# A change to a kernel

A Trainium2 kernel in Tile. Each change is traced through the code before it is run; then its result is given, and at the end why.

## The inputs

From the reference program:

~~~python
D_MODEL = 1024
BATCH = 1
SEQ = 512
DEPTH = 1
GRID_W = 64
CTX_LEN = 256
N_MIXERS = 4
EPS = 1e-6
N_MOD = 6
FNET_GROUPS = 4
FNET_GROUP_DIM = D_MODEL // FNET_GROUPS
NA_HEADS = 16
NA_HEAD_DIM = D_MODEL // NA_HEADS
NA_WIN_ROWS = 8
NA_WIN_COLS = 16
SG_CHUNK = 128
SG_GROUPS = 4
SG_DIM = D_MODEL
SG_GROUP_DIM = SG_DIM // SG_GROUPS
ATT_HEADS = 16
ATT_KV_HEADS = 4
ATT_GROUP = ATT_HEADS // ATT_KV_HEADS
ATT_HEAD_DIM = D_MODEL // ATT_HEADS
ATT_Q_BLOCK = 128
ROPE_THETA = 10000.0
FFN_DIM = 2816
FFN_CONV = 3
MIX_WIDTH = D_MODEL
RWKV_WIDTH = MIX_WIDTH // 2
POOL_WIDTH = MIX_WIDTH - RWKV_WIDTH
HEAD_SIZE = 64
N_HEADS = RWKV_WIDTH // HEAD_SIZE
D_DECAY_LORA = max(32, int(round(1.8 * RWKV_WIDTH ** 0.5 / 32)) * 32)
D_AAA_LORA = max(32, int(round(1.8 * RWKV_WIDTH ** 0.5 / 32)) * 32)
D_GATE_LORA = max(32, int(round(0.6 * RWKV_WIDTH ** 0.8 / 32)) * 32)
POOL_WINDOWS = (2, 4, 8, 16)
N_POOL_GROUPS = len(POOL_WINDOWS)
RWKV_COLS = sum(SPLIT_SIZES[:6])
def setup_inputs(seed=0):
    out = dict(first_inputs(seed))
    for name, value in second_inputs(seed + 1).items():
        if name != "x":
            out[name + "_2"] = value
    return out
def setup_inputs(seed=0):
    import zlib
    import numpy as np
    out = dict(_drawn_inputs(seed))
    spreads = {}
    factors = {'b_mod': 4.217,
     'g_norm_mix': 8.0,
     'g_norm_ffn': 7.515,
     'b_ffn_conv': 38.191,
     'w_lora_up_2': 7.835,
     'a0_2': 4.908,
     'ln_b_2': 8.0,
     'k_k_2': 3.08}
    for name, (base, spread) in spreads.items():
        noise = np.random.default_rng([zlib.crc32(name.encode()), seed]).standard_normal(out[name].shape)
        drawn = base * np.exp(spread * noise) if base else spread * noise
        out[name] = jnp.asarray(drawn.astype(out[name].dtype))
    for name, factor in factors.items():
        out[name] = (out[name] * factor).astype(out[name].dtype)
    return out
~~~

## The kernel

This version passes the check below.

~~~python
import math
import numpy as np
import concourse.bass as bass
import concourse.tile as tile
from concourse import mybir
F32 = mybir.dt.float32
F32R = mybir.dt.float32r
F16 = mybir.dt.float16
AF = mybir.ActivationFunctionType
ALU = mybir.AluOpType
MULT, ADD, SUB = ALU.mult, ALU.add, ALU.subtract
P = 128
S = 512
D = 1024
KD = D // P
FF = 2816
NF = FF // P
THIRDS = ((0, 8), (8, 15), (15, 22))
NPAIR = 4
NCH = S // P
C0 = math.exp(-0.5)
FSCALE = 1.0 / math.sqrt(512.0 * 256.0)
_VEC = [
    ("c", 8), ("b_mod", 48), ("g_mix", 8), ("g_ffn", 8), ("cw0", 22), ("cw1", 22), ("cw2", 22), ("cb", 22),
    ("g_final", 8), ("n1", 8), ("nm", 8), ("n2", 8), ("nf", 8),
    ("mu_g0", 1), ("mu_g1", 1), ("mu_r", 4), ("mu_k", 4), ("mu_v", 4),
    ("w0", 4), ("a0", 4), ("k_k", 4), ("k_a", 4), ("r_k", 4), ("ln_w", 4), ("ln_b", 4), ("pool_scale", 4),
    ("eps", 1), ("gneps", 1), ("sgn", 1),
]
_OFF = {}
_n = 0
for _name, _w in _VEC:
    _OFF[_name] = (_n, _w)
    _n += _w
NV = _n
def _cols(v):
    return np.ascontiguousarray(np.reshape(v, (-1, P)).T)
def _blocks(w):
    k, m = w.shape
    return np.ascontiguousarray(w.reshape(k // P, P, m // P, P).transpose(2, 1, 0, 3)).reshape(m // P, P, k)
def _consts():
    f = np.float32
    l = np.arange(256)[:, None].astype(np.float64)
    kc = np.concatenate([np.arange(0, 257, 2), np.arange(1, 256, 2)])[None, :]
    ks = np.concatenate([np.arange(2, 256, 2), np.arange(1, 256, 2)])[None, :]
    cl = np.cos(2 * np.pi * l * kc / 512) * FSCALE
    sl = np.sin(2 * np.pi * l * ks / 512) * FSCALE
    d = np.arange(256)
    cd = np.cos(2 * np.pi * np.outer(d, d) / 256)
    sd = np.sin(2 * np.pi * np.outer(d, d) / 256)
    lmat = np.concatenate([cl, sl, cd, sd], axis=1).astype(f).reshape(2, P, 1024)
    i = np.arange(P)
    ident = np.eye(P)
    blk = (i[:, None] // 64 == i[None, :] // 64).astype(np.float64)
    strict = (i[:, None] < i[None, :]).astype(np.float64)
    incl = (i[:, None] <= i[None, :]).astype(np.float64)
    cnt = np.zeros((P, 64))
    for gi, win in enumerate((2, 4, 8, 16)):
        cnt[:, gi * 16:(gi + 1) * 16] = 1.0 / np.minimum(np.arange(1, 17), win)
    c32 = np.concatenate([ident, blk, strict, incl, cnt], axis=1).astype(f)
    m = []
    for lev in range(7):
        b = 1 << lev
        t, s = i[:, None], i[None, :]
        m.append(-((t // (2 * b) == s // (2 * b)) & ((t // b) % 2 == 1) & ((s // b) % 2 == 0)).astype(np.float64))
    m[0] = m[0].T
    c16 = np.concatenate(m + [ident], axis=1).astype(np.float16)
    return lmat, c32, c16
_VP = np.concatenate([np.r_[j * P + 64:j * P + P, j * P:j * P + 64] for j in range(NPAIR)])
def _layout(inp):
    a = {k: np.asarray(v) for k, v in inp.items()}
    f = np.float32
    x = a["x"][0]
    out = {}
    out["xT"] = np.ascontiguousarray(x.T).reshape(KD, P, S)
    rev = np.concatenate([[256], np.arange(511, 256, -1)])
    out["xab"] = np.concatenate([x[0:256].reshape(2, P, D), x[rev].reshape(2, P, D)], axis=0)
    mp = np.concatenate([np.r_[o1:o1 + 512, o0:o0 + 512] for o1, o0 in
                         ((1024, 0), (1536, 512), (2048, 2560), (4096, 4608), (3072, 3584), (5120, 5632))])
    out["w_mod"] = np.ascontiguousarray(a["w_mod"][0][:, mp].reshape(KD, P, 6, D).transpose(2, 0, 1, 3))
    def glu(g, u):
        return np.ascontiguousarray(np.stack([_blocks(g), _blocks(u)], axis=1))
    up = a["w_ffn_up"][0]
    out["gu0"] = glu(up[:, :FF], up[:, FF:])
    out["dn0"] = _blocks(a["w_ffn_down"][0])
    out["gu1"] = glu(a["ffn1_w_gate_2"][0], a["ffn1_w_up_2"][0])
    out["dn1"] = _blocks(a["ffn1_w_down_2"][0])
    out["gu2"] = glu(a["ffn2_w_gate_2"][0], a["ffn2_w_up_2"][0])
    out["dn2"] = _blocks(a["ffn2_w_down_2"][0])
    out["fnet"] = _blocks(a["w_fnet_out"][0])
    wo = a["w_out_2"][0]
    out["wout"] = _blocks(np.concatenate([wo[:512][_VP], wo[512:]], axis=0))
    w = a["w_in_2"][0]
    wv = w[:, 1024:1536][:, _VP]
    z64, z32 = np.zeros((D, 64), f), np.zeros((D, 32), f)
    parts = [w[:, 1536:1600], z64, w[:, 1600:1696], z32]
    for j in range(NPAIR):
        for b in (w[:, 512:1024], w[:, 0:512], wv):
            parts.append(b[:, j * P:(j + 1) * P])
    parts.append(w[:, 1696:2208])
    out["win"] = _blocks(np.concatenate(parts, axis=1))
    sm = np.zeros((P, 1536), f)
    sm[0:32, 0:512] = a["w_lora_up_2"][0]
    sm[32:64, 512:1024] = a["a_lora_up_2"][0]
    sm[0:96, 1024:1536] = a["g_lora_up_2"][0][:, _VP]
    out["small"] = sm
    out["wpool"] = np.ascontiguousarray(a["w_pool_2"][0].transpose(1, 0, 2)).reshape(P, 512)
    vec = np.zeros((P, NV), f)
    def put(name, v):
        o, n = _OFF[name]
        vec[:, o:o + n] = _cols(v)
    put("c", a["c"][0])
    put("b_mod", a["b_mod"][0][mp])
    put("g_mix", a["g_norm_mix"][0])
    put("g_ffn", a["g_norm_ffn"][0])
    for t in range(3):
        put("cw%d" % t, a["w_ffn_conv"][0, t])
    put("cb", a["b_ffn_conv"][0])
    put("g_final", a["g_final"])
    put("n1", a["ffn1_norm_2"][0])
    put("nm", a["mix_norm_2"][0])
    put("n2", a["ffn2_norm_2"][0])
    put("nf", a["final_norm_2"])
    mu = a["mu_shift_2"][0]
    z = np.zeros(64, f)
    put("mu_g0", np.concatenate([mu[1536:1600], z]))
    put("mu_g1", np.concatenate([mu[1600:1696], z[:32]]))
    put("mu_r", mu[0:512])
    put("mu_k", mu[512:1024])
    put("mu_v", mu[1024:1536][_VP])
    for n in ("w0", "a0", "k_k", "k_a", "r_k", "pool_scale"):
        put(n, a[n + "_2"][0].reshape(-1))
    for n in ("ln_w", "ln_b"):
        put(n, a[n + "_2"][0][_VP])
    put("eps", np.full(P, 1e-6, f))
    put("gneps", np.full(P, 64e-5, f))
    sg = np.ones(P, f)
    sg[0] = -1.0
    put("sgn", sg)
    out["vec"] = vec
    out["lmat"], out["c32"], out["c16"] = _consts()
    return out
def _build(nc, tc, A, outT, tap=None):
    PSUM = bass.MemoryType.PSUM
    V, SC, G, PE = nc.vector, nc.scalar, nc.gpsimd, nc.tensor
    if tap is None:
        def tap(name, ap):
            pass
    def tt(out, a, b, op, eng=V):
        eng.tensor_tensor(out=out, in0=a, in1=b, op=op)
    def stt(out, a, s, b, op0, op1):
        V.scalar_tensor_tensor(out=out, in0=a, scalar=s, in1=b, op0=op0, op1=op1)
    def act(out, a, func, scale=1.0, bias=0.0):
        SC.activation(out=out, in_=a, func=func, scale=scale, bias=bias)
    def pool(name, bufs=1, space=None):
        cm = tc.tile_pool(name=name, bufs=bufs) if space is None else tc.tile_pool(name=name, bufs=bufs, space=space)
        return cm, cm.__enter__()
    pp_cm, pp = pool("pp")
    wp_cm, wp = pool("wp", 3)
    vec = pp.tile([P, NV], F32, name="vec")
    nc.sync.dma_start(out=vec, in_=A["vec"])
    def vc(name, j=0, n=1):
        o, w = _OFF[name]
        return vec[:, o + j:o + j + n]
    h = [pp.tile([P, S], F32, name=f"h{k}") for k in range(KD)]
    xh = [pp.tile([P, S], F32R, name=f"xh{k}") for k in range(KD)]
    xl = [pp.tile([P, S], F32R, name=f"xl{k}") for k in range(KD)]
    ones = pp.tile([P, P], F32, name="ones")
    V.memset(ones, 1.0)
    R1 = pp.tile([P, S], F32, name="R1")
    st_acc = pp.tile([P, S], F32, name="st_acc")
    st_last = pp.tile([P, S], F32, name="st_last")
    def wsplit(raw, n):
        wh = wp.tile([P, 1024], F32R, tag="wh", name="wh")
        SC.copy(wh[:, :n], raw[:, :n])
        wl = wp.tile([P, 1024], F32R, tag="wl", name="wl")
        tt(wl[:, :n], raw[:, :n], wh[:, :n].bitcast(F32), SUB)
        return wh, wl
    def wload(ap, n):
        raw = wp.tile([P, 1024], F32, tag="raw", name="raw")
        nc.sync.dma_start(out=raw[:, :n], in_=ap)
        return wsplit(raw, n)
    def gemm(ps, w, ks, rh, rl, first, last, k0=0):
        wh, wl = w
        n = len(ks)
        for i, k in enumerate(ks):
            cs = slice((k0 + i) * P, (k0 + i + 1) * P)
            f, l = first and i == 0, last and i == n - 1
            PE.matmul(ps, wh[:, cs], rh[k], start=f, stop=False)
            PE.matmul(ps, wh[:, cs], rl[k], start=False, stop=False)
            PE.matmul(ps, wl[:, cs], rh[k], start=False, stop=l)
    def split(k, src, scale):
        act(xh[k], src, AF.Copy, scale=scale)
        stt(xl[k], src, scale, xh[k].bitcast(F32), MULT, SUB)
    class Stat:
        def __init__(self, pool, name, acc=None, last=None, n=S, bufs=2, tag="st_sq"):
            self.pool, self.name, self.i, self.n, self.bufs, self.tag = pool, name, 0, n, bufs, tag
            self.acc = pool.tile([P, n], F32, name=name + "_acc") if acc is None else acc
            self.last = pool.tile([P, n], F32, name=name + "_last") if last is None else last
        def add(self, src, scale=1.0):
            if self.i == 0:
                act(self.acc, src, AF.Square, scale=scale)
            elif self.i == KD - 1:
                act(self.last, src, AF.Square, scale=scale)
            else:
                sq = self.pool.tile([P, self.n], F32, tag=self.tag, name="sq", bufs=self.bufs)
                act(sq, src, AF.Square, scale=scale)
                tt(self.acc, self.acc, sq, ADD, eng=G)
            self.i += 1
        def sums(self, ps):
            PE.matmul(ps, ones, self.acc, start=True, stop=False)
            PE.matmul(ps, ones, self.last, start=False, stop=True)
            return ps
    def rstd(ps, out, scale=1.0 / D):
        act(out, ps, AF.Sqrt, scale=scale, bias=vc("eps"))
        V.reciprocal(out=out, in_=out)
    cact = pp.tile([P, 8], F32, name="cact")
    act(cact, vc("c", 0, 8), AF.Silu)
    warm = pp.tile([P, 1], F32, name="warm")
    act(warm, vc("eps"), AF.Sqrt)
    def mod_steps(ci, out, on_pool, accp, rawt, tmpt, bank):
        acc = accp.tile([P, D], F32, tag="macc", name=f"macc{ci}", bufs=2 if ci < 5 else 1)
        for k in range(KD):
            raw = rawt()
            nc.sync.dma_start(out=raw, in_=A["w_mod"][ci, k])
            if k == 0:
                act(acc, raw, AF.Copy, scale=cact[:, 0:1])
            elif on_pool:
                t = tmpt()
                act(t, raw, AF.Copy, scale=cact[:, k:k + 1])
                tt(acc, acc, t, ADD, eng=G)
            else:
                stt(acc, raw, cact[:, k:k + 1], acc, MULT, ADD)
            yield
        for hh in range(2):
            pm = bank("pm").rearrange("p (j n) -> p j n", j=4)
            for j in range(4):
                cs = slice((hh * 4 + j) * P, (hh * 4 + j + 1) * P)
                PE.matmul(pm[:, j, 0:96], acc[:, cs], ones[:, 0:96], start=True, stop=True)
            tt(out[:, hh * 4:hh * 4 + 4], pm[:, :, 0], vc("b_mod", ci * 8 + hh * 4, 4), ADD)
        yield
    def run(gen):
        for _ in gen:
            pass
    dp_cm, dp = pool("dp")
    dh = [dp.tile([P, S], F32R, name=f"dh{k}") for k in range(KD)]
    dl_ = [dp.tile([P, S], F32R, name=f"dl{k}") for k in range(KD)]
    modt = [pp.tile([P, 8], F32, name=f"mod{i}") for i in range(6)]
    gt1, sc2, sh2, gt2 = modt[2:]
    gs2 = pp.tile([P, 8], F32, name="gs2")
    ps_cm, psp = pool("ps0", 1, PSUM)
    def mmb(name="mm"):
        return psp.tile([P, S], F32, tag="mm", name=name, bufs=7)
    def auxb(name="aux"):
        return psp.tile([P, S], F32, tag="aux", name=name, bufs=1)
    sp_cm, sp = pool("sp")
    xab = [sp.tile([P, D], F32, name=f"xab{i}") for i in range(4)]
    for i in (0, 2, 1, 3):
        nc.sync.dma_start(out=xab[i], in_=A["xab"][i])
    lm = sp.tile([P, 2, 1024], F32, name="lm")
    for i in range(2):
        nc.sync.dma_start(out=lm[:, i, :], in_=A["lmat"][i])
    ssq = sp.tile([P, 4], F32, name="ssq")
    rs = sp.tile([P, 4], F32, name="rs")
    rsg = sp.tile([P, 1], F32, name="rsg")
    xe = [sp.tile([P, D], F32, name=f"xe{i}") for i in range(2)]
    xeo = sp.tile([P, D], F32, name="xeo")
    xo = [xab[0], xab[1]]
    def tbt():
        return sp.tile([P, D], F32, tag="tb", name="tb", bufs=2)
    for i in range(2):
        for q in (i, 2 + i):
            junk = tbt()
            SC.activation(out=junk, in_=xab[q], func=AF.Square, accum_out=ssq[:, q:q + 1])
        act(rs[:, i:4:2], ssq[:, i:4:2], AF.Sqrt, scale=1.0 / D, bias=vc("eps"))
        V.reciprocal(out=rs[:, i:4:2], in_=rs[:, i:4:2])
        tb = tbt()
        act(tb, xab[2 + i], AF.Copy, scale=rs[:, 2 + i:3 + i])
        stt(xe[i], xab[i], rs[:, i:i + 1], tb, MULT, ADD)
        if i == 0:
            tt(rsg, rs[:, 2:3], vc("sgn"), MULT)
            tb2 = tbt()
            act(tb2, xab[2], AF.Copy, scale=rsg)
            stt(xeo, xab[0], rs[:, 0:1], tb2, MULT, ADD)
        stt(xo[i], xab[i], rs[:, i:i + 1], tb, MULT, SUB)
    gs1 = sp.tile([P, 8], F32, name="gs1")
    def mod_in(ci, on_pool):
        return mod_steps(ci, modt[ci], on_pool, sp,
                         lambda: sp.tile([P, D], F32, tag="mraw", name="mraw", bufs=3), tbt, auxb)
    def mod_half(ci):
        run(mod_in(ci, False))
        stt(gs1[:, 4 * ci:4 * ci + 4], modt[ci][:, 0:4], 1.0, vc("g_mix", 4 * ci, 4), ADD, MULT)
    def ldft(ct):
        cs = slice(ct * P, (ct + 1) * P)
        ps = mmb("zps")
        for (a, b, l0) in ((0, 129, xe[0]), (129, 257, xeo)):
            PE.matmul(ps[:, a:b], l0[:, cs], lm[:, 0, a:b], start=True, stop=False)
            PE.matmul(ps[:, a:b], xe[1][:, cs], lm[:, 1, a:b], start=False, stop=True)
        PE.matmul(ps[:, 257:512], xo[0][:, cs], lm[:, 0, 257:512], start=True, stop=False)
        PE.matmul(ps[:, 257:512], xo[1][:, cs], lm[:, 1, 257:512], start=False, stop=True)
        return ps
    def zevac(ct, ps):
        z = sp.tile([P, S], F32, tag="Z", name="Z", bufs=4)
        act(z, ps, AF.Copy, scale=gs1[:, ct:ct + 1])
        stt(z[:, 0:1], modt[ct // 4][:, 4 + ct % 4:5 + ct % 4], 512.0 * FSCALE, z[:, 0:1], MULT, ADD)
        return z
    def ddft(ct, Z):
        t = ct % 2
        ps = mmb("gps")
        for u in range(2):
            PE.matmul(ps[:, 0:257], lm[:, u, 512 + t * P:512 + (t + 1) * P], Z[u][:, 0:257], start=u == 0, stop=u == 1)
        for u in range(2):
            PE.matmul(ps[:, 257:512], lm[:, u, 768 + t * P:768 + (t + 1) * P], Z[u][:, 257:512],
                      start=u == 0, stop=u == 1)
        gsn = sp.tile([P, 255], F32, tag="gsn", name="gsn", bufs=2)
        SC.copy(gsn, ps[:, 257:512])
        F = sp.tile([P, S], F32, tag="F", name="F", bufs=2)
        tt(F[:, 2:256:2], ps[:, 1:128], gsn[:, 0:127], SUB)
        tt(F[:, 510:256:-2], ps[:, 1:128], gsn[:, 0:127], ADD)
        tt(F[:, 1:256:2], ps[:, 129:257], gsn[:, 127:255], SUB)
        tt(F[:, 511:256:-2], ps[:, 129:257], gsn[:, 127:255], ADD)
        V.tensor_copy(F[:, 0:257:256], ps[:, 0:129:128])
        SC.copy(xh[ct], F)
        tt(xl[ct], F, xh[ct].bitcast(F32), SUB, eng=G)
        tap(f"F{ct}", F)
    for hf in range(2):
        lps = [ldft(4 * hf + c) for c in range(4)]
        mod_half(hf)
        for g in (2 * hf, 2 * hf + 1):
            Z = [zevac(2 * g + t, lps[2 * (g % 2) + t]) for t in range(2)]
            for t in range(2):
                ddft(2 * g + t, Z)
    def later():
        yield from mod_in(2, True)
        yield from mod_in(3, False)
        stt(gs2, sc2, 1.0, vc("g_ffn", 0, 8), ADD, MULT)
        yield from mod_in(4, True)
    lat = later()
    def adv(n):
        for _ in range(n):
            next(lat, None)
    for k in range(4):
        nc.sync.dma_start(out=h[k], in_=A["xT"][k])
    adv(5)
    st = Stat(sp, "s1", st_acc, st_last)
    for m in range(KD):
        w = wload(A["fnet"][m], 1024)
        if m < 4:
            nc.sync.dma_start(out=h[m + 4], in_=A["xT"][m + 4])
        ps = mmb("fps")
        gemm(ps, w, range(KD), xh, xl, True, True)
        adv(4)
        stt(h[m], ps, gt1[:, m:m + 1], h[m], MULT, ADD)
        st.add(h[m])
    adv(99)
    for m in range(KD):
        act(dh[m], h[m], AF.Copy, scale=gs2[:, m:m + 1])
        stt(dl_[m], h[m], gs2[:, m:m + 1], dh[m].bitcast(F32), MULT, SUB)
    sp_cm.__exit__(None, None, None)
    fp_cm, fp = pool("f0")
    Ra = fp.tile([P, S], F32, name="Ra")
    Rb = fp.tile([P, S], F32, name="Rb")
    def zmake():
        rstd(st.sums(auxb("s1")), Ra)
        for k in range(KD):
            zz = fp.tile([P, S], F32, tag="cv", name="zz", bufs=2)
            tt(zz, h[k], Ra, MULT)
            z2 = fp.tile([P, S], F32, tag="sl", name="z2", bufs=2)
            act(z2, zz, AF.Identity, scale=gs2[:, k:k + 1], bias=sh2[:, k:k + 1])
            SC.copy(xh[k], z2)
            tt(xl[k], z2, xh[k].bitcast(F32), SUB)
            tap(f"z{k}", z2)
    def ffn(fp, mmb, gu, dn, hidden, down_scale, post, late, first=None, halves=False):
        ring = {}
        def put(f, hm):
            hh = fp.tile([P, S], F32R, tag="hmh", name="hmh", bufs=11)
            SC.copy(hh, hm)
            hl = fp.tile([P, S], F32R, tag="hml", name="hml", bufs=11)
            tt(hl, hm, hh.bitcast(F32), SUB)
            ring[f] = (hh, hl)
        def emit_up(f):
            ws = [wload(A[gu][f, i], 1024) for i in range(2)]
            pss = [mmb(f"up{i}") for i in range(2)]
            if f == 0:
                for k in range(KD):
                    for i in range(2):
                        gemm(pss[i], ws[i], [k], xh, xl, k == 0, k == KD - 1, k0=k)
                late()
            else:
                for i in range(2):
                    gemm(pss[i], ws[i], range(KD), xh, xl, True, True)
            put(f, hidden(f, pss[0], pss[1]))
        nxt = 0 if first is None else first(put)
        for ti, (a, b) in enumerate(THIRDS):
            for f in range(nxt, min(b + 1, NF)):
                emit_up(f)
            nxt = min(b + 1, NF)
            lastt = ti == len(THIRDS) - 1
            for hv in range(2 if lastt and halves else 1):
                tok = slice(256 * hv, 256 * hv + 256) if lastt and halves else slice(0, S)
                rh = {f: ring[f][0][:, tok] for f in range(a, b)}
                rl = {f: ring[f][1][:, tok] for f in range(a, b)}
                for m in range(KD):
                    w = wload(A[dn][m, :, a * P:b * P], (b - a) * P)
                    ps = mmb("dps")[:, 0:tok.stop - tok.start]
                    gemm(ps, w, range(a, b), rh, rl, True, True)
                    stt(h[m][:, tok], ps, down_scale(m), h[m][:, tok], MULT, ADD)
                    if lastt:
                        post(m, tok)
    def conv_hidden(f, pg, pu):
        t = fp.tile([P, S], F32, tag="cv", name="cv", bufs=2)
        act(t, pg, AF.Identity, scale=vc("cw1", f), bias=vc("cb", f))
        stt(t[:, 1:S], pg[:, 0:S - 1], vc("cw0", f), t[:, 1:S], MULT, ADD)
        stt(t[:, 0:S - 1], pg[:, 1:S], vc("cw2", f), t[:, 0:S - 1], MULT, ADD)
        s = fp.tile([P, S], F32, tag="sl", name="sl", bufs=2)
        act(s, t, AF.Silu)
        hm = fp.tile([P, S], F32, tag="hm", name="hm", bufs=2)
        tt(hm, s, pu, MULT)
        next(mod5, None)
        return hm
    mod5 = mod_steps(5, gt2, False, fp, lambda: wp.tile([P, D], F32, tag="raw", name="mraw"), None, auxb)
    def first0(put):
        s2 = fp.tile([P, KD, 2], F32R, name="s2hl")
        SC.copy(s2[:, :, 0], sh2)
        tt(s2[:, :, 1], sh2, s2[:, :, 0].bitcast(F32), SUB)
        bsb = fp.tile([P, 4], F32, name="bsb")
        pss = {}
        bps = mmb("bps")
        for f in range(2):
            for i in range(2):
                w = wload(A["gu0"][f, i], 1024)
                j = 2 * f + i
                ps = pss[j] = mmb(f"fu{i}")
                gemm(ps, w, range(KD), dh, dl_, True, True)
                if j == 0:
                    zmake()
                for k in range(KD):
                    cs = slice(k * P, (k + 1) * P)
                    PE.matmul(bps[:, 4 * j:4 * j + 2], w[0][:, cs], s2[:, k, :], start=k == 0, stop=False)
                    PE.matmul(bps[:, 4 * j:4 * j + 2], w[1][:, cs], s2[:, k, :], start=False, stop=k == KD - 1)
        bv = bps[:, 0:16].rearrange("p (j n) -> p j n", n=4)
        b0 = fp.tile([P, 4], F32, name="b0")
        SC.copy(b0, bv[:, :, 0])
        tt(bsb, bv[:, :, 1], b0, ADD)
        for f in range(2):
            vv = []
            for i in range(2):
                t = fp.tile([P, S], F32, tag="uu", name="du", bufs=2)
                tt(t, pss[2 * f + i], Ra, MULT)
                act(t, t, AF.Identity, bias=bsb[:, 2 * f + i:2 * f + i + 1])
                vv.append(t)
            put(f, conv_hidden(f, vv[0], vv[1]))
        return 2
    gfn = fp.tile([P, 8], F32, name="gfn")
    tt(gfn, vc("g_final", 0, 8), vc("n1", 0, 8), MULT)
    sa, sb = Stat(fp, "s2a", st_acc, st_last), Stat(fp, "s2b")
    def post0(m, tok):
        split(m, h[m], gfn[:, m:m + 1])
        sa.add(h[m])
        sb.add(h[m], scale=vc("g_final", m))
    ffn(fp, mmb, "gu0", "dn0", conv_hidden, lambda m: gt2[:, m:m + 1], post0, None, first=first0)
    def late1():
        rstd(sa.sums(auxb("s2a")), Ra)
        tt(R1, Ra, Ra, MULT)
        tt(Rb, sb.sums(auxb("s2b")), R1, MULT)
        rstd(Rb, Rb)
        tt(R1, Ra, Rb, MULT)
        for k in range(KD):
            stt(h[k], h[k], vc("g_final", k), Ra, MULT, MULT)
            tap(f"x2_{k}", h[k])
    def glu_hidden(fp):
        def hidden(f, pg, pu):
            t = fp.tile([P, S], F32, tag="cv", name="cv", bufs=2)
            tt(t, pg, R1, MULT)
            s = fp.tile([P, S], F32, tag="sl", name="sl", bufs=2)
            act(s, t, AF.Silu)
            u = fp.tile([P, S], F32, tag="uu", name="uu", bufs=2)
            tt(u, pu, R1, MULT)
            hm = fp.tile([P, S], F32, tag="hm", name="hm", bufs=2)
            tt(hm, s, u, MULT, eng=G)
            return hm
        return hidden
    s3 = Stat(fp, "s3", st_acc, st_last)
    def post1(m, tok):
        split(m, h[m], vc("nm", m))
        s3.add(h[m])
        tap(f"x3_{m}", h[m])
    ffn(fp, mmb, "gu1", "dn1", glu_hidden(fp), lambda m: 0.5, post1, late1)
    fp_cm.__exit__(None, None, None)
    ps_cm.__exit__(None, None, None)
    dp_cm.__exit__(None, None, None)
    dr_cm = tc.tile_pool(name="dr", bufs=1, space=bass.MemoryType.DRAM)
    dr = dr_cm.__enter__()
    hres = [dr.tile([P, S], F32, name=f"hres{k}") for k in range(KD)]
    for k in range(KD):
        nc.gpsimd.dma_start(out=hres[k], in_=h[k])
    with tc.tile_pool(name="rk", bufs=1) as rk, tc.tile_pool(name="ps3", bufs=1, space=PSUM) as psp:
        c32 = rk.tile([P, 576], F32, name="c32")
        nc.gpsimd.dma_start(out=c32, in_=A["c32"])
        c16 = rk.tile([P, 1024], F16, name="c16")
        nc.gpsimd.dma_start(out=c16, in_=A["c16"])
        sm = rk.tile([P, 1536], F32, name="sm")
        nc.gpsimd.dma_start(out=sm, in_=A["small"])
        ident, blk = c32[:, 0:128], c32[:, 128:256]
        mask = c32[:, 256:512].unsqueeze(1).to_broadcast([P, 2, 256])
        cnt = c32[:, 512:576]
        id16 = c16[:, 896:1024]
        om = rk.tile([P, 14], F32, name="om")
        o = _OFF["mu_g0"][0]
        V.tensor_scalar(out=om, in0=vec[:, o:o + 14], scalar1=-1.0, scalar2=1.0, op0=MULT, op1=ADD)
        nrk = rk.tile([P, 4], F32, name="nrk")
        V.tensor_scalar(out=nrk, in0=vc("r_k", 0, 4), scalar1=-1.0, scalar2=None, op0=MULT)
        omka = rk.tile([P, 4], F32, name="omka")
        V.tensor_scalar(out=omka, in0=vc("k_a", 0, 4), scalar1=-1.0, scalar2=1.0, op0=MULT, op1=ADD)
        Sb = [None] + [rk.tile([P, P], F32, name=f"S{i}") for i in (1, 2, 3)]
        for t in Sb[1:]:
            G.memset(t, 0.0)
        phis = [rk.tile([P, 2, P], F32, name="phi")]
        for t in phis:
            G.memset(t, 0.0)
        def T(tag, n=S, dt=F32, bufs=1):
            return rk.tile([P, n], dt, tag=tag, name=tag, bufs=bufs)
        def T4(tag, dt=F32, bufs=1):
            return rk.tile([P, NCH, P], dt, tag=tag, name=tag, bufs=bufs)
        def bank(tag):
            return psp.tile([P, S], F32, tag=tag, name=tag, bufs={"pj": 2, "mm": 4, "qq": 2}[tag])
        def ch(t):
            return t.rearrange("p (c n) -> p c n", c=NCH)
        def bc(m):
            return m.unsqueeze(1).to_broadcast([P, NCH, P])
        def mm4(ps, lhs, rhs):
            for c in range(NCH):
                PE.matmul(ps[:, c * P:(c + 1) * P], lhs(c), rhs(c), start=True, stop=True)
        def proj(mt):
            w = wload(A["win"][mt], 1024)
            ps = bank("pj")
            for k in range(KD):
                gemm(ps, w, [k], xh, xl, k == 0, k == KD - 1, k0=k)
                if k % 2:
                    yield
            return ps
        def shifted(mt, mi, tag, bufs=1):
            ps = yield from proj(mt)
            if mt == 0:
                rstd(s3.sums(bank("qq")), R2)
            pr = T("praw", 528)
            G.memset(pr[:, 0:1], 0.0)
            tt(pr[:, 1:513], ps, R2, MULT)
            t = T("psh")
            act(t, pr[:, 0:512], AF.Copy, scale=vec[:, o + mi:o + mi + 1])
            out = T(tag, bufs=bufs)
            stt(out, pr[:, 1:513], om[:, mi:mi + 1], t, MULT, ADD)
            yield
            return out
        def lora(base, rhs, j, tag):
            ps = bank(tag)
            PE.matmul(ps, sm[:, base + j * P:base + (j + 1) * P], rhs, start=True, stop=True)
            return ps
        R2 = rk.tile([P, S], F32, name="R2")
        L = {}
        prep, mid = {}, {}
        ys = [None] * 8
        def p_stage(j):
            if j == 0:
                L["g0"] = yield from shifted(0, 0, "g0")
                L["th"] = T("th")
                act(L["th"], L["g0"], AF.Tanh)
                L["sgm"] = yield from shifted(1, 1, "sgm")
                act(L["sgm"], L["sgm"], AF.Sigmoid)
            ps = lora(0, L["th"], j, "qq")
            sg = T("sg")
            act(sg, ps, AF.Sigmoid, bias=vc("w0", j))
            ps = lora(512, L["g0"], j, "qq")
            a = T("a")
            act(a, ps, AF.Sigmoid, bias=vc("a0", j))
            yield
            cum = T("cum")
            for c in range(NCH):
                cs = slice(c * P, (c + 1) * P)
                V.tensor_tensor_scan(out=cum[:, cs], data0=ones, data1=sg[:, cs], initial=0.0, op0=MULT, op1=ADD)
            dl = T("dl", 528)[:, 0:516].rearrange("p (c n) -> p c n", c=NCH)
            cumc = ch(cum)
            tt(dl[:, :, 1:129], cumc, cumc[:, :, 63:64].to_broadcast([P, NCH, P]), SUB)
            V.tensor_scalar(out=dl[:, :, 0:1], in0=cumc[:, :, 63:64], scalar1=-1.0, scalar2=None, op0=MULT)
            gm = rk.tile([P, 4], F32, tag="gm", name="gm", bufs=2)
            tt(gm[:, 0:3], dl[:, 0:3, 128], cumc[:, 1:4, 63], ADD)
            act(gm[:, 0:3], gm[:, 0:3], AF.Exp, scale=-C0)
            em = rk.tile([P, NCH, P], F32, tag="sg", name="em")
            act(em, dl[:, :, 1:129], AF.Exp, scale=C0)
            ep = dl
            act(ep, dl, AF.Exp, scale=-C0)
            yield
            k = yield from shifted(2 + 3 * j, 6 + j, "k")
            kk = T("kk")
            act(kk, k, AF.Copy, scale=vc("k_k", j))
            kq = T("cum")
            act(kq, k, AF.Square, scale=vc("k_k", j))
            ps = bank("qq")
            PE.matmul(ps, blk, kq, start=True, stop=True)
            V.tensor_scalar(out=kq, in0=ps, scalar1=1e-24, scalar2=None, op0=ALU.max)
            act(kq, kq, AF.Sqrt)
            V.reciprocal(out=kq, in_=kq)
            tt(kk, kk, kq, MULT)
            be = T("be")
            tt(be, kk, a, MULT, eng=G)
            tt(ch(be), ch(be), em, MULT, eng=G)
            kf = T("kf", bufs=2)
            act(kf, a, AF.Identity, scale=vc("k_a", j), bias=omka[:, j:j + 1])
            tt(kf, kf, k, MULT)
            ka = T("ka")
            tt(ch(ka), ch(kf), em, MULT, eng=G)
            al = kk
            tt(ch(al), ch(kk), ep[:, :, 0:128], MULT)
            yield
            r = yield from shifted(3 + 3 * j, 2 + j, "a")
            rho = T("rho", bufs=2)
            tt(ch(rho), ch(r), ep[:, :, 1:129], MULT)
            rkf = kf
            tt(rkf, r, kf, MULT, eng=G)
            yield
            v = yield from shifted(4 + 3 * j, 10 + j, "v", bufs=2)
            prep[j] = dict(al=al, be=be, ka=ka, rho=rho, rkf=rkf, v=v, gm=gm)
        def m_stage(j):
            d = prep[j]
            al, be, ka, rho, v, gm = d["al"], d["be"], d["ka"], d["rho"], d["v"], d["gm"]
            AR = rk.tile([P, NCH, 2, 2, P], F32, tag="AR", name="AR")
            for hh in range(2):
                q, z = slice(64 * hh, 64 * hh + 64), slice(64 - 64 * hh, 128 - 64 * hh)
                G.memset(AR[z, :, hh], 0.0)
                SC.copy(AR[q, :, hh, 0, :], ch(al)[q])
                SC.copy(AR[q, :, hh, 1, :], ch(rho)[q])
            AQ = rk.tile([P, NCH, 2, 2, P], F32, tag="AQ", name="AQ")
            BQ = rk.tile([P, NCH, 2, 2, P], F32, tag="BQ", name="BQ")
            at16 = [T4(f"at{hh}", F16) for hh in range(2)]
            for src, dst in ((be, AQ), (ka, BQ)):
                for c in range(NCH):
                    ps = bank("mm")
                    PE.matmul(ps, src[:, c * P:(c + 1) * P], AR[:, c].rearrange("p a b n -> p (a b n)"),
                              start=True, stop=True)
                    tt(dst[:, c].rearrange("p a b n -> p a (b n)"), ps.rearrange("p (a n) -> p a n", a=2), mask, MULT)
                    yield
            TT, Tm = [None, None], [None, None]
            for hh in range(2):
                G.tensor_scalar(out=at16[hh], in0=AQ[:, :, hh, 0, :], scalar1=1.0, scalar2=0.0, op0=MULT, op1=ADD)
                TT[hh] = T4(f"TT{hh}", F16)
                tt(TT[hh], at16[hh], bc(c16[:, 0:128]), MULT)
                tt(TT[hh], TT[hh], bc(id16), ADD)
                tt(AQ[:, :, hh, 0, :], AQ[:, :, hh, 0, :], bc(ident), ADD, eng=G)
            for hh in range(2):
                ps = bank("mm")
                mm4(ps, lambda c: TT[hh][:, c, :], lambda c: id16)
                Tm[hh] = T4(f"Tm{hh}", F16)
                SC.copy(Tm[hh], ch(ps))
            yield
            rh = [T4(f"rh{hh}") for hh in range(2)]
            vt, bt, kt = T("vt"), T("bt"), T("kt")
            def tokm(src, dst):
                ps = bank("mm")
                for c in range(NCH):
                    PE.transpose(ps[:, c * P:(c + 1) * P], src[:, c * P:(c + 1) * P], ident)
                if dst is not None:
                    SC.copy(dst, ps)
                else:
                    for hh in range(2):
                        q = slice(64 * hh, 64 * hh + 64)
                        SC.copy(rh[hh][:, :, q], ch(ps)[:, :, q])
            def gmat(hh):
                ps = bank("mm")
                mm4(ps, lambda c: BQ[:, c, hh, 0, :], lambda c: vt[:, c * P:(c + 1) * P])
                q = slice(64 - 64 * hh, 128 - 64 * hh)
                SC.mul(rh[hh][:, :, q], ch(ps)[:, :, q], -1.0)
            extra = [lambda: tokm(al, None), lambda: tokm(v, vt), lambda: tokm(be, bt), lambda: tokm(ka, kt),
                     lambda: gmat(0), lambda: gmat(1)]
            TT32 = [None, None]
            for lev in range(1, 7):
                b = 1 << lev
                xn, y1, y2 = [None, None], [None, None], [None, None]
                for hh in range(2):
                    e = lambda t: t.rearrange("p c (n two b) -> p c n two b", two=2, b=b)
                    y0 = bank("mm")
                    for c in range(NCH):
                        PE.matmul(y0[:, c * 64:(c + 1) * 64], at16[hh][:, c, :], e(Tm[hh])[:, c, :, 0, :],
                                  start=True, stop=True)
                    xn[hh] = T4(f"xn{hh}", F16, bufs=2)
                    G.memset(e(xn[hh])[:, :, :, 1, :], 0.0)
                    mk = c16[:, lev * P:(lev + 1) * P].rearrange("p (n two b) -> p n two b", two=2, b=b)[:, :, 0, :]
                    tt(e(xn[hh])[:, :, :, 0, :], y0[:, 0:256].rearrange("p (c n b) -> p c n b", c=NCH, b=b),
                       mk.unsqueeze(1).to_broadcast([P, NCH, 64 // b, b]), MULT)
                    yield
                for hh in range(2):
                    e = lambda t: t.rearrange("p c (n two b) -> p c n two b", two=2, b=b)
                    if lev < 6:
                        ps = bank("mm")
                        for c in range(NCH):
                            PE.matmul(ps[:, c * 64:(c + 1) * 64], TT[hh][:, c, :], e(xn[hh])[:, c, :, 0, :],
                                      start=True, stop=True)
                        ps2 = bank("mm")
                        for c in range(NCH):
                            PE.matmul(ps2[:, c * 64:(c + 1) * 64], xn[hh][:, c, :], e(TT[hh])[:, c, :, 1, :],
                                      start=True, stop=True)
                        pv = lambda t: t[:, 0:256].rearrange("p (c n b) -> p c n b", c=NCH, b=b)
                        tt(e(Tm[hh])[:, :, :, 0, :], e(Tm[hh])[:, :, :, 0, :], pv(ps), ADD)
                        tt(e(TT[hh])[:, :, :, 1, :], e(TT[hh])[:, :, :, 1, :], pv(ps2), ADD)
                    else:
                        ps2 = bank("mm")
                        mm4(ps2, lambda c: xn[hh][:, c, :], lambda c: TT[hh][:, c, :])
                        TT32[hh] = T4(f"TT32{hh}")
                        tt(TT32[hh], TT[hh], ch(ps2), ADD)
                    yield
                extra[lev - 1]()
                yield
            X = [None, None]
            for hh in range(2):
                ps = bank("mm")
                mm4(ps, lambda c: TT32[hh][:, c, :], lambda c: rh[hh][:, c, :])
                X[hh] = T4(f"X{hh}")
                SC.copy(X[hh], ch(ps))
                yield
            for it in range(1):
                rr = [None, None]
                for hh in range(2):
                    ps = bank("mm")
                    mm4(ps, lambda c: AQ[:, c, hh, 0, :], lambda c: X[hh][:, c, :])
                    rr[hh] = T4(f"rr{hh}")
                    tt(rr[hh], rh[hh], ch(ps), SUB)
                    yield
                for hh in range(2):
                    ps = bank("mm")
                    mm4(ps, lambda c: TT32[hh][:, c, :], lambda c: rr[hh][:, c, :])
                    tt(X[hh], X[hh], ch(ps), ADD)
                    yield
            y0 = T("y0")
            rt = rk.tile([P, 3, P], F32, tag="rt", name="rt")
            for hh in range(2):
                q, z = slice(64 * hh, 64 * hh + 64), slice(64 - 64 * hh, 128 - 64 * hh)
                ps = bank("mm")
                for c in range(NCH):
                    cs = slice(c * P, (c + 1) * P)
                    PE.matmul(ps[:, cs], X[hh][:, c, :], AQ[:, c, hh, 1, :], start=True, stop=False,
                              skip_group_check=True)
                    PE.matmul(ps[z, cs], vt[:, c * P + 64 - 64 * hh:c * P + 128 - 64 * hh], BQ[:, c, hh, 1, :],
                              start=False, stop=True, skip_group_check=True)
                tt(rt[q], ch(rho)[q, 1:4], ch(ps)[q, 1:4], SUB)
                SC.copy(y0[z], ps[z])
                yield
            phi = phis[0]
            ps = bank("mm")
            psq = bank("mm")
            for c in (1, 2):
                for hh in range(2):
                    q = slice(64 * hh, 64 * hh + 64)
                    PE.matmul(ps[q, (c - 1) * 64:c * 64], X[hh][:, c, q], bt[:, c * P + 64 * hh:c * P + 64 * hh + 64],
                              start=True, stop=True)
            for c in range(3):
                for hh in range(2):
                    q = slice(64 * hh, 64 * hh + 64)
                    z = slice(64 - 64 * hh, 128 - 64 * hh)
                    kc = slice(c * P + 64 * hh, c * P + 64 * hh + 64)
                    PE.matmul(psq[q, c * 64:(c + 1) * 64], kt[:, kc], vt[:, c * P + 64 - 64 * hh:c * P + 128 - 64 * hh],
                              start=True, stop=False)
                    PE.matmul(psq[q, c * 64:(c + 1) * 64], bt[:, kc], X[hh][:, c, z], start=False, stop=True)
            for hh in range(2):
                q = slice(64 * hh, 64 * hh + 64)
                tt(phi[q, :, q], ident[q, q].unsqueeze(1).to_broadcast([64, 2, 64]),
                   ps[q, 0:128].rearrange("p (c n) -> p c n", c=2), SUB)
            psi = rk.tile([P, 3, 64], F32, tag="psi", name="psi")
            for c in range(3):
                act(psi[:, c, :], psq[:, c * 64:(c + 1) * 64], AF.Copy, scale=gm[:, c:c + 1])
            yield
            mid[j] = dict(y0=y0, rt=rt, phi=phi, psi=psi)
        def q_stage(j):
            d, e = prep[j], mid[j]
            rt, phi, psi, gm = e["rt"], e["phi"], e["psi"], d["gm"]
            yps = bank("qq")
            for c in range(3):
                ps = None
                if c > 0:
                    ps = bank("qq")
                    PE.matmul(ps[:, 0:P], phi[:, c - 1, :], Sb[c], start=True, stop=True)
                for hh in range(2):
                    q, z = slice(64 * hh, 64 * hh + 64), slice(64 - 64 * hh, 128 - 64 * hh)
                    if c == 0:
                        V.tensor_copy(Sb[1][q, z], psi[q, 0, :])
                    else:
                        stt(Sb[c + 1][q, z], ps[q, z], gm[q, c:c + 1], psi[q, c, :], MULT, ADD)
                PE.matmul(yps[:, c * P:(c + 1) * P], Sb[c + 1], rt[:, c, :], start=True, stop=True)
                yield
            y = e["y0"]
            tt(y[:, P:S], y[:, P:S], yps[:, 0:384], ADD)
            tap(f"yr{j}", y)
            ps = bank("qq")
            PE.matmul(ps, blk, y, start=True, stop=True)
            stt(y, ps, -1.0 / 64.0, y, MULT, ADD)
            yield
            yq = T("yq")
            act(yq, y, AF.Square)
            ps = bank("qq")
            PE.matmul(ps, blk, yq, start=True, stop=True)
            act(yq, ps, AF.Sqrt, scale=1.0 / 64.0, bias=vc("gneps"))
            V.reciprocal(out=yq, in_=yq)
            yield
            tt(y, y, yq, MULT)
            act(y, y, AF.Identity, scale=vc("ln_w", j), bias=vc("ln_b", j))
            brk = rk.tile([P, P], F32, tag="brk", name="brk")
            act(brk, blk, AF.Identity, scale=nrk[:, j:j + 1], bias=vc("r_k", j))
            ps = bank("qq")
            PE.matmul(ps, brk, d["rkf"], start=True, stop=True)
            bv = T("yq")
            tt(bv, ps, d["v"], MULT)
            tt(y, y, bv, ADD, eng=G)
            yield
            ps = lora(1024, L["sgm"], j, "qq")
            yf = h[4 + j] if j < 3 else T("kk")
            tt(yf, y, ps, MULT)
            tap(f"yf{j}", yf)
            ys[j] = yf
            yield
        def pool_stage():
            wpl = wp.tile([P, 1024], F32, tag="raw", name="wpl")
            nc.sync.dma_start(out=wpl[:, 0:512], in_=A["wpool"])
            wpk = T("be")
            SC.copy(wpk, wpl[:, 0:512])
            for gi, win in enumerate((2, 4, 8, 16)):
                ps = yield from proj(14 + gi)
                cur = T("praw", 528)
                G.memset(cur[:, 0:16], 0.0)
                tt(cur[:, 16:528], ps, R2, MULT)
                pl = T("psh")
                G.tensor_scalar(out=pl, in0=cur[:, 16:528], scalar1=-1.0, scalar2=0.0, op0=MULT, op1=ADD)
                w = 1
                while w < win:
                    nx = T("dl" if w in (1, 4) else "praw", 528)
                    G.memset(nx[:, 0:16], 0.0)
                    tt(nx[:, 16:528], cur[:, 16:528], cur[:, 16 - w:528 - w], ADD, eng=G)
                    cur = nx
                    w *= 2
                stt(pl[:, 16:512], cur[:, 32:528], 1.0 / win, pl[:, 16:512], MULT, ADD)
                tt(cur[:, 16:32], cur[:, 16:32], cnt[:, gi * 16:gi * 16 + 16], MULT)
                tt(pl[:, 0:16], cur[:, 16:32], pl[:, 0:16], ADD)
                yield
                ps = bank("qq")
                PE.matmul(ps, wpk[:, gi * P:(gi + 1) * P], pl, start=True, stop=True)
                yf = h[gi]
                act(yf, ps, AF.Copy, scale=vc("pool_scale", gi))
                tap(f"yf{4 + gi}", yf)
                ys[4 + gi] = yf
                yield
            for k in (4, 5, 6, 7):
                ysplit(k)
                yield
        def ysplit(k):
            src = ys[k]
            if k >= 4:
                yh[k], yl[k] = xh[k - 4], xl[k - 4]
            else:
                yh[k] = T(("be", "ka", "k", "praw")[k], (S, S, S, 528)[k], dt=F32R)[:, 0:S]
                yl[k] = T(("sg", "cum", "a", "psh")[k], dt=F32R)
            SC.copy(yh[k], src)
            tt(yl[k], src, yh[k].bitcast(F32), SUB)
            m = k - 4 if k >= 4 else k + 4
            nc.gpsimd.dma_start(out=h[m], in_=hres[m])
        yh, yl = {}, {}
        def wcat(parts):
            raw = wp.tile([P, 1024], F32, tag="raw", name="wraw")
            n = 0
            for ap, shape in parts:
                w = int(np.prod(shape))
                nc.sync.dma_start(out=raw[:, n:n + w].rearrange("p (m n) -> p m n", m=shape[0]), in_=ap)
                n += w
            return wsplit(raw, n)
        s4 = Stat(rk, "s4", st_acc, st_last, tag="rho")
        W = A["wout"]
        acc = {}
        def wout_stage():
            for m in range(6):
                w = wload(W[m], 1024)
                acc[m] = bank("mm" if m < 4 else "pj")
                for i, k in enumerate((4, 5, 6, 7, 0, 1, 2)):
                    gemm(acc[m], w, [k], yh, yl, i == 0, False, k0=k)
                    yield
        def wout_tail():
            w = wcat([(W[6:8, :, 512:1024].rearrange("m p n -> p m n"), (2, 512))])
            w3 = wcat([(W[0:6, :, 384:512].rearrange("m p n -> p m n"), (6, 128))])
            w67 = wcat([(W[6:8, :, 0:512].rearrange("m p n -> p m n"), (2, 512))])
            for m in (6, 7):
                acc[m] = bank("qq")
                gemm(acc[m], w, [4, 5, 6, 7], yh, yl, True, False, k0=4 * (m - 6))
            for m in range(KD):
                if m < 6:
                    gemm(acc[m], w3, [3], yh, yl, False, True, k0=m)
                else:
                    gemm(acc[m], w67, [0, 1, 2, 3], yh, yl, False, True, k0=4 * (m - 6))
                tt(h[m], h[m], acc[m], ADD)
                split(m, h[m], vc("n2", m))
                s4.add(h[m])
                tap(f"x4_{m}", h[m])
        def drive(main, *fill):
            fill = [[g, r, 0.0] for g, r in fill]
            for _ in main:
                for f in fill:
                    f[2] += f[1]
                    while f[2] >= 1.0 and f[0] is not None:
                        f[2] -= 1.0
                        if next(f[0], "end") == "end":
                            f[0] = None
            for f in fill:
                if f[0] is not None:
                    for _ in f[0]:
                        pass
        drive(p_stage(0))
        for j in range(NPAIR):
            fills = [(p_stage(j + 1) if j < 3 else pool_stage(), 0.6)]
            if j > 0:
                fills.insert(0, (q_stage(j - 1), 0.4))
            drive(m_stage(j), *fills)
        for k in (0, 1, 2):
            ysplit(k)
        drive(wout_stage(), (q_stage(3), 0.5))
        ysplit(3)
        wout_tail()
    dr_cm.__exit__(None, None, None)
    fp_cm, fp = pool("f2")
    ps_cm, psp = pool("ps4", 8, PSUM)
    def mm2(name="mm"):
        return psp.tile([P, S], F32, tag="mm", name=name)
    def late2():
        rstd(s4.sums(mm2("s4")), R1)
    s5 = [Stat(fp, f"s5{i}", n=256) for i in range(2)]
    hn = [None] * KD
    R5 = [fp.tile([P, 256], F32, name=f"R5{i}") for i in range(2)]
    def post2(m, tok):
        hv = tok.start // 256
        if m == 0 and hv == 0:
            act(warm, warm, AF.Sqrt)
        s5[hv].add(h[m][:, tok])
        if m % 2:
            hn[m] = fp.tile([P, 256], F32, tag="hn", name="hn", bufs=4)
            act(hn[m], h[m][:, tok], AF.Copy, scale=vc("nf", m))
        if m == KD - 1:
            rstd(s5[hv].sums(mm2("s5")[:, 0:256]), R5[hv])
            for k in range(KD):
                ot = fp.tile([P, 256], F32, tag="ot", name="ot", bufs=8)
                if k % 2:
                    tt(ot, hn[k], R5[hv], MULT, eng=G)
                else:
                    stt(ot, h[k][:, tok], vc("nf", k), R5[hv], MULT, MULT)
                eng = nc.sync if k % 2 == 0 else nc.scalar
                eng.dma_start(out=outT[k][:, tok], in_=ot)
    ffn(fp, mm2, "gu2", "dn2", glu_hidden(fp), lambda m: 0.5, post2, late2, halves=True)
    ps_cm.__exit__(None, None, None)
    fp_cm.__exit__(None, None, None)
    wp_cm.__exit__(None, None, None)
    pp_cm.__exit__(None, None, None)
def kernel(**inputs):
    import concourse.bacc as bacc
    from concourse.bass_utils import run_bass_kernel_spmd
    arrays = _layout(inputs)
    nc = bacc.Bacc("TRN2", target_bir_lowering=False, num_devices=1)
    A = {k: nc.dram_tensor("in_" + k, v.shape, mybir.dt.from_np(v.dtype), kind="ExternalInput").ap()
         for k, v in arrays.items()}
    outT = nc.dram_tensor("out_0", (KD, P, S), F32, kind="ExternalOutput").ap()
    with tile.TileContext(nc) as tc:
        _build(nc, tc, A, outT)
    r = run_bass_kernel_spmd(nc, [{"in_" + k: v for k, v in arrays.items()}], core_ids=[0])
    got = r.results[0]["out_0"]
    return np.ascontiguousarray(np.reshape(got, (D, S)).T)[None]
~~~

## The check

Each version is built for the chip and then run in the instruction-level simulator with its race detector on. The run must end, and the outputs must be finite and agree with the reference within bounds. A version can fail by a data race, a semaphore race, a deadlock, NaN or inf, wrong values, a read of memory that it has not written, or a refusal by the build. The simulator fills memory that was never written with NaN and refuses most reads of bytes that still belong to an earlier tile. Tile gives a tile its slot at its first write; tiles of one tag take their slots in the order in which the code first writes them, while other ready work may be reordered; a deadlock over slots is found when the kernel is built.

## Change 1, to the kernel above

~~~diff
--- before.py
+++ after.py
@@ -222,7 +222,7 @@
         acc = accp.tile([P, D], F32, tag="macc", name=f"macc{ci}", bufs=2 if ci < 5 else 1)
         for k in range(KD):
             raw = rawt()
-            nc.sync.dma_start(out=raw, in_=A["w_mod"][ci, k])
+            (nc.gpsimd if 2 <= ci < 5 else nc.sync).dma_start(out=raw, in_=A["w_mod"][ci, k])
             if k == 0:
                 act(acc, raw, AF.Copy, scale=cact[:, 0:1])
             elif on_pool:
@@ -286,7 +286,8 @@
     gs1 = sp.tile([P, 8], F32, name="gs1")
     def mod_in(ci, on_pool):
         return mod_steps(ci, modt[ci], on_pool, sp,
-                         lambda: sp.tile([P, D], F32, tag="mraw", name="mraw", bufs=3), tbt, auxb)
+                         lambda: sp.tile([P, D], F32, tag="mrawp" if on_pool else "mraw", name="mraw",
+                                         bufs=2), tbt, auxb)
     def mod_half(ci):
         run(mod_in(ci, False))
         stt(gs1[:, 4 * ci:4 * ci + 4], modt[ci][:, 0:4], 1.0, vc("g_mix", 4 * ci, 4), ADD, MULT)
@@ -314,14 +315,14 @@
                       start=u == 0, stop=u == 1)
         gsn = sp.tile([P, 255], F32, tag="gsn", name="gsn", bufs=2)
         SC.copy(gsn, ps[:, 257:512])
-        F = sp.tile([P, S], F32, tag="F", name="F", bufs=2)
+        F = sp.tile([P, S], F32, tag="F", name="F", bufs=1)
         tt(F[:, 2:256:2], ps[:, 1:128], gsn[:, 0:127], SUB)
         tt(F[:, 510:256:-2], ps[:, 1:128], gsn[:, 0:127], ADD)
         tt(F[:, 1:256:2], ps[:, 129:257], gsn[:, 127:255], SUB)
         tt(F[:, 511:256:-2], ps[:, 129:257], gsn[:, 127:255], ADD)
         V.tensor_copy(F[:, 0:257:256], ps[:, 0:129:128])
         SC.copy(xh[ct], F)
-        tt(xl[ct], F, xh[ct].bitcast(F32), SUB, eng=G)
+        tt(xl[ct], F, xh[ct].bitcast(F32), SUB)
         tap(f"F{ct}", F)
     for hf in range(2):
         lps = [ldft(4 * hf + c) for c in range(4)]
@@ -330,29 +331,32 @@
             Z = [zevac(2 * g + t, lps[2 * (g % 2) + t]) for t in range(2)]
             for t in range(2):
                 ddft(2 * g + t, Z)
-    def later():
+    def later_pool():
         yield from mod_in(2, True)
+        yield from mod_in(4, True)
+    def later_dve():
         yield from mod_in(3, False)
         stt(gs2, sc2, 1.0, vc("g_ffn", 0, 8), ADD, MULT)
-        yield from mod_in(4, True)
-    lat = later()
-    def adv(n):
-        for _ in range(n):
-            next(lat, None)
+        yield
+    lat = [later_pool(), later_dve()]
+    def adv(*n):
+        for g, c in zip(lat, n):
+            for _ in range(c):
+                next(g, None)
     for k in range(4):
         nc.sync.dma_start(out=h[k], in_=A["xT"][k])
-    adv(5)
-    st = Stat(sp, "s1", st_acc, st_last)
+    adv(3, 0)
+    st = Stat(sp, "s1", st_acc, st_last, bufs=1)
     for m in range(KD):
         w = wload(A["fnet"][m], 1024)
         if m < 4:
             nc.sync.dma_start(out=h[m + 4], in_=A["xT"][m + 4])
         ps = mmb("fps")
         gemm(ps, w, range(KD), xh, xl, True, True)
-        adv(4)
+        adv(3, 2)
         stt(h[m], ps, gt1[:, m:m + 1], h[m], MULT, ADD)
         st.add(h[m])
-    adv(99)
+    adv(99, 99)
     for m in range(KD):
         act(dh[m], h[m], AF.Copy, scale=gs2[:, m:m + 1])
         stt(dl_[m], h[m], gs2[:, m:m + 1], dh[m].bitcast(F32), MULT, SUB)
~~~

### Trace

Step 1. The hunks in order.
- `mod_steps`: for ci 2, 3 and 4 the `w_mod` load moves from `nc.sync` to `nc.gpsimd`.
- `mod_in`: tag `mraw` with 3 slots becomes `mrawp` (on_pool) and `mraw`, 2 slots each.
- `ddft`: tag `F` goes from 2 slots to 1, and the `xl[ct]` subtraction moves from GpSimd to VectorE.
- `later` is split into `later_pool` (ci 2, then 4) and `later_dve` (ci 3, then `gs2`, then a yield). `adv` takes one count per generator.
- Schedule: `adv(5)` becomes `adv(3, 0)`, `adv(4)` becomes `adv(3, 2)`, and `adv(99)` becomes `adv(99, 99)`. `Stat` for `s1` takes `bufs=1` for `st_sq`.

Step 2. The load on the GpSimd queue. Is the DMA legal there? Source and destination are both F32 with shape [128, 1024], so there is no cast and no transpose. The Trainium skill's DMA page ties only transposes to the SP/ACT queues, and a plain copy from GpSimd is allowed. The destination is SBUF, and Tile supplies the semaphores. Legal.

Step 3. Could the in-order GpSimd queue close a cycle? For ci=2 the code order per k is: DMA into `raw`, ACT writes `t` (tag `tb`, 2 slots), then GpSimd `tt(acc, acc, t, ADD, eng=G)`. The DMA of step k+2 needs the `mrawp` slot of step k, which is released by the ACT copy of step k. That copy waits for a `tb` slot released by the GpSimd add of step k-2. Everything waited on stands earlier in code order. For ci=3 the `mraw` slot is released by a VectorE `stt(acc, raw, ...)`, which waits only on its own load and the previous `acc`. No cycle appears.

Step 4. Space in `sp`. Before: `mraw` 3 x 4096 = 12288 bytes, `F` 2 x 2048, `st_sq` 2 x 2048, total 20480. After: `mrawp` 8192 + `mraw` 8192 + `F` 2048 + `st_sq` 2048 = 20480. The growth is zero bytes.

Step 5. `F` with one slot. For ct=0 VectorE writes F, ACT reads it in `SC.copy(xh[ct], F)`, and VectorE reads it in `tt(xl[ct], F, ...)`. For ct=1 the first write `tt(F[:, 2:256:2], ...)` waits for both reads of ct=0, which precede it in code. All 512 columns are written: evens 2..254 and odds 1..255 below 256, 0 and 256 by the copy, 510 down to 258 and 511 down to 257 above. The VectorE operands are SBUF tensors, all starting at partition 0. Closed.

Step 6. `st_sq` with one slot. `sq` of m=2 reuses the slot after the GpSimd add of m=1, which is earlier in code. It costs time only.

Step 7. The `macc` ring, 2 slots, now with two generators alive. acc0 and acc1 were finished by `mod_half`. acc2 is first written in `adv(3, 0)`, acc3 in the m=0 `adv`, and acc4 only after ci=2 has run its final matmuls. So acc4 needs the slot that acc2 leaves, and the last readers of acc2 are already issued. The ring holds at most acc3 plus one of acc2 or acc4. No deadlock. `auxb` has one bank; each `pm` is evacuated by the `tt` into `out` in the same generator step, so two `pm` tiles never interleave.

Step 8. Which call of the generator writes `gt1`? `gt1` is `modt[2]` by `gt1, sc2, sh2, gt2 = modt[2:]`. In `mod_steps` each k from 0 to 7 ends in a `yield`, so calls 1 to 8 cover k=0..7. The line `tt(out[:, hh * 4:hh * 4 + 4], pm[:, :, 0], vc("b_mod", ...), ADD)` runs only in call 9, before the last `yield`. `later_pool` begins with `yield from mod_in(2, True)`, so its 9th call is the one that writes `modt[2]`.

Step 9. Counting calls before the first reader. Old code: `adv(5)` gives 5, and `adv(4)` at m=0 gives 9, so `gt1` was written just before `stt(h[0], ps, gt1[:, 0:1], h[0], MULT, ADD)`. The old numbers were exact. New code: `adv(3, 0)` makes 3 calls of `later_pool` (k=0, 1, 2). At m=0 `adv(3, 2)` makes 3 more (k=3, 4, 5), 6 in total. Then comes `stt(h[m], ps, gt1[:, m:m + 1], h[m], MULT, ADD)` with m=0, which reads `gt1[:, 0:1]`. Call 9 happens in the `adv(3, 2)` of m=1 (k=6, k=7, then the evacuation).

Step 10. Does the zip in `adv` add calls? `for g, c in zip(lat, n)` pairs `later_pool` with 3 and `later_dve` with 2. `later_dve` starts with ci=3, which writes `modt[3]` only. So nothing advances ci=2 further.

Step 11. Could another line write `modt[2]` earlier? `mod_half` runs with ci 0 and 1 and writes `modt[0]` and `modt[1]`. `gt1` has no other writer, and each `modt` tile is its own named tile in `pp` with no predecessor. Could Tile reorder so the write comes first? Dependencies follow code order: the read at m=0 precedes the write at m=1, so the later write is ordered after the read. The column read by m=0 therefore has no producer.

Step 12. From m=1 on the counts hold: call 9 comes within m=1's `adv`, before its `stt`. At m=7 `later_pool` has 3 + 24 = 27 calls, past the 18 for ci 2 and 4. `later_dve` has 16 of its 10, so `gs2` is written well before the `dh` loop. Only the m=0 read is early.

Step 13. Weighing. The single fault is certain on every schedule: at m=0 `gt1[:, 0:1]` is read before its first write. It would surface as a read of never-written memory, whether flagged at the tile without a slot or as the NaN fill entering `h[0]`. Slots, queues and space otherwise close. The forecast is an unwritten read, with NaN or a build refusal as the less likely labels for the same fault.

Verdict before the run: it reads memory that it has not written, or goes out of bounds (chance of passing: 3 in 100).

### Result

The version read memory that it had not written, or went out of bounds.

~~~text
RuntimeError: Attempt to read data for sbuf tensor mod2_117 (id: 55) accessed memory that's uninitialized
~~~

## Trying a fix

Steps 8 and 9 found this fault: `mod2_117` is `modt[2]`, that is `gt1`, and the simulator flags its read as uninitialized. `adv(3, 0)` and the first `adv(3, 2)` give six calls of nine. The repair must supply three more before the m=0 `stt`; the prologue is outside the repeated schedule.

~~~diff
--- before.py
+++ after.py
@@ -346,5 +346,5 @@
     for k in range(4):
         nc.sync.dma_start(out=h[k], in_=A["xT"][k])
-    adv(3, 0)
+    adv(6, 0)
     st = Stat(sp, "s1", st_acc, st_last, bufs=1)
     for m in range(KD):
~~~

Six calls plus three at m=0 make nine, so both halves of `gt1` are written before `stt(h[0], ...)`. Then `acc4` is first written at m=1, after the matmuls that read `acc2`, while `acc3` holds the other `macc` slot. `gs2` comes in call 10 of `later_dve`, at m=4. No tile grows. The remaining risk is a fault hidden behind the first, in the GpSimd loads or the single-slot tags; the traced order of their waits makes it small. Chance of passing: 94 in 100.

The patched version passed the check.

The run confirms the call count: with nine calls made, the m=0 read of `gt1` passes. It does not test the GpSimd loads or the single-slot tags one by one, and the patched version was not run on a chip. The patch cures the fault. It gives up the interleaving of three ci=2 steps with the `fnet` loop, now emitted before it. Three extra calls inside the m=0 `adv` would also serve.

## Why change 1 failed

The deciding rule, no read of unwritten bytes, is the check's. Tile orders conflicting accesses to the same bytes as the code emits them, so a write emitted after a read gives it no producer. The starting kernel was protected by its count: `adv(5)` plus `adv(4)` is 9.

A chip would be harmed (not run). By the code nothing fills `gt1` before that read, so `h[0]` would take stale gate values into the residual.

The trace in hindsight. The forecast was right, by the right cause; step 9 decided it.

Step 3, "released by a VectorE `stt(acc, raw, ...)`", is untrue at k=0, where `act(acc, raw, AF.Copy, scale=cact[:, 0:1])` on ScalarE reads `raw`; it closes no cycle. Its order for ci=2 is likewise untrue at k=0: the same `act` writes `acc` directly, with no `t` and no GpSimd add, so at k=2 there is no add of step k-2 to wait for. That closes no cycle either.

Step 5, "The VectorE operands are SBUF tensors", is untrue: the `tt` lines into `F` read `ps`, which `mmb` takes from the PSUM pool. Each has one PSUM input.

The space total holds, 20480 bytes before and after, and so do step 12's 27 and 16 calls for the failing version; the patched version makes 30 calls of `later_pool` by m=7. Its pass settles the doubts about the GpSimd loads and the slots together, and in the simulator only.

To carry over. When a change splits a Python generator that interleaves emitted work, or alters how many steps it is advanced, count the `next` calls up to the line that writes each result. Compare that with the calls made before its first reader, on the first trip of the loop.
